# A change to a kernel

A Trainium2 kernel in raw Bass. Each change is traced through the code before it is run; then its result is given, and at the end why.

## The inputs

From the reference program:

~~~python
D_MODEL = 1024
BATCH = 1
SEQ = 512
DEPTH = 1
MIX_WIDTH = D_MODEL
HEAD_DIM = 64
N_HEADS = (MIX_WIDTH // 2) // HEAD_DIM
N_KV_HEADS = 2
ATTN_WIDTH = N_HEADS * HEAD_DIM
KV_WIDTH = N_KV_HEADS * HEAD_DIM
CONV_CH = MIX_WIDTH - ATTN_WIDTH
CONV_GROUPS = CONV_CH // HEAD_DIM
CONV_W = 31
IN_WIDTH = ATTN_WIDTH + 2 * KV_WIDTH + 2 * CONV_CH
Q_BLOCK = 128
GRID_W = 64
ROPE_THETA = 10000.0
ROPE_AXIS_DIM = HEAD_DIM // 2
N_KEYS = 128
N_EXPERTS = N_KEYS * N_KEYS
PEER_HEADS = 8
PEER_DQ = 256
PEER_TOPK = 16
TOKEN_CHUNK = 128
EPS = 1e-6
NORM_EPS = 1e-6
RWKV_HEAD = 64
RWKV_HEADS = D_MODEL // RWKV_HEAD
RWKV_DIM = RWKV_HEADS * RWKV_HEAD
DECAY_LORA = 64
ICLR_LORA = 64
GATE_LORA = 160
GN_EPS = 64e-5
RWKV_SPLIT = (RWKV_DIM, RWKV_DIM, RWKV_DIM, DECAY_LORA, ICLR_LORA, GATE_LORA)
RWKV_COLS = sum(RWKV_SPLIT)
NSA_HEAD = 64
NSA_HEADS = D_MODEL // NSA_HEAD
NSA_GROUPS = 4
NSA_HPG = NSA_HEADS // NSA_GROUPS
NSA_KV = NSA_GROUPS * NSA_HEAD
CMP_BLOCK = 32
SLC_BLOCK = 64
def setup_inputs(seed=0):
    out = dict(first_inputs(seed))
    for name, value in second_inputs(seed + 1).items():
        if name != "x":
            out[name + "_2"] = value
    return out
def setup_inputs(seed=0):
    import zlib
    import numpy as np
    out = dict(_drawn_inputs(seed))
    spreads = {}
    factors = {'q_norm_g': 7.224,
     'k_norm_g': 7.859,
     'conv_ln_b': 3.293,
     'rwkv_ln_b_2': 3.805,
     'cmp_pos_k_2': 8.0,
     'ffn_conv_b_2': 3.555}
    for name, (base, spread) in spreads.items():
        noise = np.random.default_rng([zlib.crc32(name.encode()), seed]).standard_normal(out[name].shape)
        drawn = base * np.exp(spread * noise) if base else spread * noise
        out[name] = __import__('jax').numpy.asarray(drawn.astype(out[name].dtype))
    for name, factor in factors.items():
        out[name] = (out[name] * factor).astype(out[name].dtype)
    return out
~~~

## The kernel

This version passes the check below. Parts that the changes do not touch are left out, as marked.

~~~python
import math
from contextlib import ExitStack
import numpy as np
import concourse.bass as bass
from concourse import mybir
F32 = mybir.dt.float32
BF16 = mybir.dt.bfloat16
U32 = mybir.dt.uint32
ALU = mybir.AluOpType
ACT = mybir.ActivationFunctionType
AX = mybir.AxisListType.X
P = 128
D = 1024
# ... lines 14 to 27 left out
PH, TOPK, NKEYS = 8, 16, 128
GROUP = 4
EARLY = 64
EARLY_PICKING = 48
EARLY_RING = 3
LIVE = GROUP - EARLY // 32
DT = S - P
TCH = 32
# ... lines 36 to 68 left out
class Core:
# ... lines 70 to 74 left out
    def sb(self, name, shape, dt=F32):
        return self.ctx.enter_context(self.nc.sbuf_tensor(name, shape, dt))
# ... lines 77 to 86 left out
    def col(self, name, k, rows=P):
# ... lines 88 to 108 left out
class First:
# ... lines 110 to 112 left out
        rows = run.rows(0)
# ... lines 114 to 119 left out
        rows = self.quarters[q]
# ... lines 121 to 126 left out
        rows, cols = self.quarters[q], slice(0, self.run.width)
        act.wait_ge(self.landed[q], 16 * len(self.run.source(0)))
        act.copy(self.slot.hi[:, rows, cols], self.slot.raw[:, rows, cols]).then_inc(self.high_done, 1)
    def low(self, eng, q):
        rows, cols = self.quarters[q], slice(0, self.run.width)
        eng.wait_ge(self.high_done, q + 1)
        eng.tensor_tensor(self.slot.lo[:, rows, cols], self.slot.raw[:, rows, cols], self.slot.hi[:, rows, cols],
                          ALU.subtract).then_inc(self.low_done, 1)
class TileNorm:
    def __init__(self, k, ctx, name, gain, banks, xn, first=None):
        def sb(part, shape):
            return ctx.enter_context(k.nc.sbuf_tensor(f"{name}_{part}", shape, F32))
# ... lines 139 to 147 left out
    def load(self, sp):
        sp.dma_start(self.row[:], self.k.dram[self.gain].unsqueeze(0).to_broadcast([P, D])).then_inc(self.row_landed, 16)
# ... lines 150 to 154 left out
    def mean(self, dve, t):
        dve.wait_ge(self.squares, t + 1)
        dve.tensor_scalar(self.st[:, 1, t:t + 1], self.st[:, 0, t:t + 1], 1.0 / D, EPS, ALU.mult, ALU.add).then_inc(self.means, 1)
# ... lines 158 to 194 left out
class BankNorm:
    def __init__(self, k, ctx, name, gain, bank, tmp, junk):
        def sb(part, shape):
            return ctx.enter_context(k.nc.sbuf_tensor(f"{name}_{part}", shape, F32))
# ... lines 199 to 204 left out
    def load(self, sp):
        sp.dma_start(self.row[:], self.k.dram[self.gain].unsqueeze(0).to_broadcast([P, D])).then_inc(self.row_landed, 16)
# ... lines 207 to 211 left out
    def mean(self, dve, t):
# ... lines 213 to 216 left out
        dve.tensor_scalar(st[:, 3, t:t + 1], st[:, 2, t:t + 1], 1.0 / D, EPS, ALU.mult, ALU.add).then_inc(self.means, 1)
# ... lines 218 to 244 left out
        self.before, self.enter = before, enter
        self.rows = rows or (lambda local: KD)
        self.sums = sums or (lambda local: (0, True, True))
def stream_product(k, name, runs, slots, first=None, lead=None, tail=None, along=None, beside=None, zeroed=None,
# ... lines 249 to 268 left out
    def wait_low(eng, c):
        if c == 0:
            eng.wait_ge(first.low_done, QS)
        else:
            eng.wait_ge(lo_done, c)
# ... lines 274 to 283 left out
    with nc.Block() as block:
# ... lines 285 to 396 left out
        def _(pe):
            def rows_of_bank(c, j, rows):
                r, local = plan[c]
                xh, xl = r.acts or (k.xh, k.xl)
                _, wh, wl = weights(c)
# ... lines 402 to 523 left out
class StoreTail:
    def __init__(self, k, post):
        self.k, self.post = k, post
        self.stored = k.sem("result_stored")
# ... lines 528 to 544 left out
    def sync(self, sp):
        for t in range(NT):
            sp.wait_ge(self.post.added, 2 * t + 2)
            sp.dma_start(self.k.dram["out"][t * P:(t + 1) * P, :], self.k.x[:, t, :]).then_inc(self.stored, 16)
        sp.wait_ge(self.stored, 16 * NT)
# ... lines 550 to 630 left out
class MixIn:
    def __init__(self, k, ctx, qkv, ag):
        def sb(name, shape):
            return ctx.enter_context(k.nc.sbuf_tensor(name, shape, F32))
# ... lines 635 to 641 left out
        self.loaded = k.sem("mix_loaded")
# ... lines 643 to 648 left out
    def load(self, sp):
        sp.dma_start(self.rope[:], self.k.dram["rope"].rearrange("(t p) c -> p t c", p=P)).then_inc(self.loaded, 16)
        sp.dma_start(self.gains[:], self.k.dram["qk_gains"]).then_inc(self.loaded, 16)
# ... lines 652 to 671 left out
    def rotate_or_gate(self, dve, c, j, bank):
# ... lines 673 to 677 left out
        if t == 0:
            dve.wait_ge(self.qk_root, 1)
            self.link(dve, dve.reciprocal(st[:, 3], st[:, 2]))
            dve.wait_ge(self.loaded, 32)
# ... lines 682 to 698 left out
def mix_heads_and_conv(k, mix, ahead):
    nc, ps = k.nc, k.ps
    qkv, rot, hp, glu_done, rotated = mix.qkv, mix.rot, mix.hp, mix.glu_done, mix.rotated
    with ExitStack() as stage:
        def sb(name, shape, dt=F32):
            return stage.enter_context(nc.sbuf_tensor(name, shape, dt))
# ... lines 705 to 927 left out
class EarlyColumns:
    def __init__(self, k, ctx, rows):
        def sb(name, shape, dt=F32):
            return ctx.enter_context(k.nc.sbuf_tensor(name, shape, dt))
        self.k = k
        self.keys = sb("keys", [P, 2, NKEYS])
# ... lines 934 to 937 left out
        self.ge = sb("early_gelu_columns", [P, 4, DT])
        self.keys_landed = k.sem("pick_loaded")
        self.u_landed = [k.sem(f"early_u_landed{n}") for n in range(4)]
        self.ge_stored = [k.sem(f"early_gelu_stored{n}") for n in range(4)]
        self.u_hi, self.u_lo, self.h_ready, self.ge_done = [
# ... lines 943 to 947 left out
    def load(self, sp, i):
        if i >= EARLY:
            return
        if i >= 4:
            sp.wait_ge(self.u_lo, i - 3)
        sp.dma_start(self.u_raw[:, i % 4], self.k.dram["u"][early_row(i):early_row(i) + 1].rearrange("i p c n -> p (i c) n")
                     ).then_inc(self.u_landed[i % 4], 16)
    def store(self, sp, i):
        sp.wait_ge(self.ge_done, i + 1)
        sp.dma_start(self.k.dram["early_gelu"][:, i, :], self.ge[:, i % 4, :]).then_inc(self.ge_stored[i % 4], 16)
    def low(self, eng, i):
        n = i % EARLY_RING
        eng.wait_ge(self.u_hi, i + 1)
        if i >= EARLY_RING:
            eng.wait_ge(self.h_ready, i - EARLY_RING + 1)
        eng.tensor_tensor(self.ul[:, n], self.u_raw[:, i % 4], self.uh[:, n], ALU.subtract).then_inc(self.u_lo, 1)
    def bank(self, i):
        return 4 + i % 4 if i < EARLY_PICKING else 6 + i % 2
    def dense(self, pe, count):
        for _ in range(count):
            i, m = divmod(self.passed, 3 * KD)
            d, n = divmod(m, 3)
            if m == 0:
                pe.wait_ge(self.u_lo, i + 1)
# ... lines 972 to 976 left out
            ins = pe.matmul(self.k.ps[:, self.bank(i), 0:DT], u[:, i % EARLY_RING, d, :], x[:, d, P:],
# ... lines 978 to 981 left out
    def high(self, act, i):
        if i >= EARLY:
# ... lines 984 to 988 left out
    def gelu(self, act, i):
        act.wait_ge(self.h_ready, i + 1)
        if i >= 4:
            act.wait_ge(self.ge_stored[i % 4], 16 * (i // 4))
        act.activation(self.ge[:, i % 4, :], self.k.ps[:, self.bank(i), 0:DT], ACT.Gelu_apprx_tanh).then_inc(self.ge_done, 1)
PIECES = ((0, 0, 1, 16), (16, 1, 3, 8), (32, 3, 8, 4), (52, 8, 16, 1))
CANDIDATES = 60
def pick_experts(k, pq, sel, rows, early):
    nc, ps = k.nc, k.ps
    NHH = 2 * PH
    with ExitStack() as stage:
        def sb(name, shape, dt=F32):
            return stage.enter_context(nc.sbuf_tensor(name, shape, dt))
        keys, iota16 = early.keys, early.iota16
        sc = sb("key_scores", [P, 2, NHH, NKEYS])
        sc2 = sb("key_scores_rest", [P, NHH, NKEYS])
# ... lines 1005 to 1033 left out
        with nc.Block() as block:
            @block.sync
            def _(sp):
                for i in range(EARLY_PICKING):
                    early.store(sp, i)
                    early.load(sp, i + 4)
            @block.gpsimd
            def _(pool):
                for i in range(EARLY_PICKING + EARLY_RING):
                    early.low(pool, i)
            @block.tensor
            def _(pe):
                pe.wait_ge(early.keys_landed, 32)
# ... lines 1047 to 1063 left out
                for t in range(NT):
                    for n in range(PER_TILE):
                        early.dense(pe, 3 * KD)
# ... lines 1067 to 1071 left out
            def _(act):
                def keep(t):
# ... lines 1074 to 1076 left out
                    for b in range(4):
                        last = act.copy(sc[:, t % 2, 4 * b:4 * b + 4, :],
                                        ps[:, b, :].rearrange("p (h n) -> p h n", n=NKEYS))
                    last.then_inc(kept, 1)
                for i in range(EARLY_RING):
                    early.high(act, i)
                keep(0)
                for t in range(NT):
                    for n in range(PER_TILE):
                        early.gelu(act, PER_TILE * t + n)
                        early.high(act, PER_TILE * t + n + EARLY_RING)
# ... lines 1088 to 1098 left out
            def _(dve):
                dve.wait_ge(early.keys_landed, 32)
# ... lines 1101 to 1115 left out
                def tile(t, slot):
# ... lines 1117 to 1177 left out
                    gate = rows.gates[:] if t == 0 else out[:, slot, 2, :]
                    ins = dve.tensor_tensor(gate.rearrange("p (h k) -> p h k", k=TOPK), ex[:, slot],
                                            tot[:, 1, :].unsqueeze(2).to_broadcast([P, PH, TOPK]), ALU.mult)
                    if t == 0:
                        link(ins)
                        for f in range(2):
                            link(dve.scalar_tensor_tensor(flatf[:, f, :], out[:, slot, f, :], float(NKEYS), out[:, slot, 1 - f, :],
# ... lines 1185 to 1190 left out
class ExpertRows:
    def __init__(self, k, ctx):
        def sb(name, shape, dt=F32):
            return ctx.enter_context(k.nc.sbuf_tensor(name, shape, dt))
        self.u_raw = k.room[:].rearrange("p d s -> p (d s)").rearrange("p (n d c) -> p n d c", n=2 * LIVE, c=P)
        self.u_landed = [k.sem(f"u_landed{j}") for j in range(2 * LIVE)]
        self.v_raw = [part[:].rearrange("p d s -> p (d s)").bitcast(F32)[:, n * D:(n + 1) * D]
                      for part in (k.oah, k.oal) for n in range(GROUP // 2)]
        self.ge_in = sb("gelu_early_rows", [P, 2, GROUP - LIVE, DT])
        self.first = sb("first_tile_normed", [P, D])
        self.index = sb("first_tile_rows", [P, 2, PH * TOPK], U32)
# ... lines 1202 to 1207 stand in the diff
    def load_v(self, k, sp, i, j):
        sp.dma_start(self.v_raw[j], k.dram["v"][bass.ds(i, 1)].rearrange("i p d -> p (i d)")
                     ).then_inc(self.v_landed[j], 16)
    def load_gelu(self, k, sp, g, slot):
        rows = GROUP - LIVE
# ... lines 1213 to 1215 left out
def spread_gates(k, sel, rows, early):
    nc, ps = k.nc, k.ps
    NB = 16
    TI = 2
    QUADS = TCH // 4
    RING = 6
    NBATCH = DT // NB
    PASSES = (EARLY - EARLY_PICKING) * 3 * KD // NBATCH
    def finished(i):
# ... lines 1225 to 1230 stand in the diff
        first = stage.enter_context(nc.sbuf_tensor("one_hot_first", [P, 2, NB // TI, NKEYS, TI], BF16))
# ... lines 1232 to 1238 stand in the diff
        gate_lo = k.sem("gate_lo_ready")
        first_hot = k.sem("first_one_hots_ready")
        second_hot = k.sem("second_one_hots_ready")
# ... lines 1242 to 1244 left out
        stored = [k.sem(f"piece_stored{s}") for s in range(2)]
        with nc.Block() as block:
            @block.sync
            def _(sp):
                sp.dma_start(iota[:], k.dram["iota"]).then_inc(loaded, 16)
                for j in range(GROUP):
                    rows.load_v(k, sp, j, j)
                rows.load_gelu(k, sp, 0, 0)
                def store(c):
# ... lines 1254 to 1271 stand in the diff
                dve.tensor_tensor(sel16[:, 3], sel[:, 2], sel16[:, 2], ALU.subtract).then_inc(gate_lo, 1)
                dve.wait_ge(halves, 2)
                dve.wait_ge(gate_lo, 1)
                row = iota_t[:].unsqueeze(1).to_broadcast([P, NB // TI, NKEYS, TI])
                def picks(which, i):
                    return sel16[:, which, bass.ds(NB * i, NB)].rearrange("p (g t) -> p g t", t=TI
                                 ).unsqueeze(2).to_broadcast([P, NB // TI, NKEYS, TI])
# ... lines 1279 to 1286 left out
                for i in range(NBATCH):
                    batch(i, i % 2, i // 2)
                    for n in finished(i - 2) if i >= 2 else []:
                        if n + EARLY_RING < EARLY:
                            early.low(dve, n + EARLY_RING)
            @block.tensor
            def _(pe):
# ... lines 1294 to 1307 left out
                for i in range(NBATCH):
                    for n in range(4):
                        quad(4 * i + n)
                    early.dense(pe, PASSES)
            @block.scalar
            def _(act):
                act.copy(sel16[:, 2], sel[:, 2]).then_inc(gate_hi, 1)
                act.copy(sel16[:, 0:2], sel[:, 0:2]).then_inc(halves, 1)
                act.wait_ge(loaded, 16)
                act.copy(iota_t[:], iota[:].unsqueeze(2).to_broadcast([P, NKEYS, TI])).then_inc(halves, 1)
                def keep(q):
                    c, n = divmod(q, QUADS)
                    if n == 0 and c >= 2:
                        act.wait_ge(stored[c % 2], 16 * (c // 2))
                    act.wait_ge(spread, 4 * q + 4)
                    act.copy(tab[:, c % 2, :, 4 * n:4 * n + 4].rearrange("p i t -> p t i"),
                             ps[:, q % RING, :].rearrange("p (t i) -> p t i", i=NKEYS)).then_inc(kept, 1)
                for i in range(NBATCH):
                    for n in range(4):
                        keep(4 * i + n)
                    for n in finished(i):
                        early.gelu(act, n)
                        early.high(act, n + EARLY_RING)
def sum_pieces(d):
    at0, end, out = d * DT, (d + 1) * DT, []
    while at0 < end:
        stop = min(end, (at0 // 512 + 1) * 512)
        out.append((at0 // 512, at0 % 512, at0 - d * DT, stop - at0))
        at0 = stop
    return out
def run_experts(k, rows):
    nc, ps = k.nc, k.ps
    NG = NKEYS // GROUP
    SCORE_BANK = 6
    with ExitStack() as stage:
        def sb(name, shape, dt=F32):
# ... lines 1344 to 1360 stand in the diff
        wts = sb("gathered_weights", [P, 2, GROUP])
        g_landed = [k.sem(f"g_landed{s}") for s in range(2)]
        gu_landed = [k.sem(f"gathered_u_landed{j}") for j in range(GROUP)]
        gv_landed = [k.sem(f"gathered_v_landed{j}") for j in range(GROUP)]
        u_hi = k.sem("u_hi_done")
        u_lo = k.sem("u_lo_done")
# ... lines 1367 to 1378 left out
        def first_and_last(eng, body):
            body(0, 0, 0)
            pairs(eng, 1, NG - 1, body)
            body(NG - 1, (NG - 1) % 2, (NG - 1) // 2)
        def is_last(g):
            return isinstance(g, int) and g == NG - 1
# ... lines 1385 to 1390 stand in the diff
                    pool.indirect_dma_start(gu[:, n % GROUP, :], None, u_table,
                                            bass.IndirectOffsetOnAxis(ap=rows.index[:, 0, n:n + 1], axis=0)
                                            ).then_inc(gu_landed[n % GROUP], 16)
                def gather_v(n):
                    pool.indirect_dma_start(gv[:, n % GROUP, :], None, v_table,
# ... lines 1396 to 1401 left out
                for n in range(NKEYS):
                    if n + GROUP < NKEYS:
# ... lines 1404 to 1409 left out
            def _(sp):
                def load(g, slot, turn):
                    if at(g, 2):
                        sp.wait_ge(g_done, GROUP * g - GROUP)
                    sp.dma_start(gate[:, slot].rearrange("p c i t -> p c (i t)"),
# ... lines 1415 to 1418 left out
                    for j in range(GROUP):
                        if j < LIVE and not is_last(g):
                            if at(g, 1):
                                sp.wait_ge(u_lo, LIVE * g + (j - LIVE + 1))
                            rows.load_u(k, sp, g + 1, 1 - slot, j)
# ... lines 1424 to 1429 stand in the diff
                def u_high(g, slot, turn, j):
                    act.wait_ge(u_landed[slot * LIVE + j], 16 * turn + 16)
                    act.copy(uh[:, j], u_raw[:, slot * LIVE + j]).then_inc(u_hi, 1)
                def v_high(g, j):
# ... lines 1434 to 1437 left out
                def group(g, slot, turn):
                    for j in range(GROUP):
                        if j < LIVE:
                            act.wait_ge(h_ready, LIVE * g + (j + 1))
                            if at(g, 1):
                                act.wait_ge(g_done, GROUP * g + (j - 2))
                            act.activation(ge[:, j, :], ps[:, SCORE_BANK + j, 0:DT],
                                           ACT.Gelu_apprx_tanh).then_inc(ge_done, 1)
                        elif not is_last(g):
                            u_high(g + 1, 1 - slot, turn + slot, j - LIVE)
# ... lines 1448 to 1453 left out
                        act.copy(wh[:, j, :], gh[:, j % 2, :]).then_inc(w_hi, 1)
# ... lines 1455 to 1465 left out
            def _(dve):
                def u_low(g, slot, j):
                    dve.wait_ge(u_hi, LIVE * g + (j + 1))
                    dve.tensor_tensor(ul[:, j], u_raw[:, slot * LIVE + j], uh[:, j], ALU.subtract).then_inc(u_lo, 1)
# ... lines 1470 to 1474 left out
                def add_row(g, slot, j):
# ... lines 1476 to 1478 left out
                    dve.scalar_tensor_tensor(k.x[:, 0, :], gv[:, j, :], wts[:, slot, j:j + 1], k.x[:, 0, :], ALU.mult, ALU.add
                                             ).then_inc(added, 1)
                def group(g, slot, turn):
                    for j in range(GROUP):
# ... lines 1483 to 1485 left out
                        dve.tensor_tensor_reduce(prod[:], gu[:, j, :], rows.first[:], 1.0, 0.0, ALU.mult, ALU.add,
# ... lines 1487 to 1491 left out
                        if j < LIVE:
                            dve.wait_ge(ge_done, LIVE * g + (j + 1))
                            src = ge[:, j, :]
                        else:
                            dve.wait_ge(ge_landed[slot], 16 * turn + 16)
                            src = ge_in[:, slot, j - LIVE, :]
                        if at(g, 1) or j >= 2:
                            dve.wait_ge(w_lo, GROUP * g + (j - 1))
                        dve.tensor_tensor(gh[:, j % 2, :].rearrange("p (c t) -> p c t", t=TCH),
                                          src.rearrange("p (c t) -> p c t", t=TCH),
                                          gate[:, slot, :, j, :], ALU.mult).then_inc(g_done, 1)
                        if j >= LIVE and not is_last(g):
                            u_low(g + 1, 1 - slot, j - LIVE)
# ... lines 1505 to 1510 left out
                        dve.tensor_tensor(wl[:, j, :], gh[:, j % 2, :], wh[:, j, :], ALU.subtract).then_inc(w_lo, 1)
# ... lines 1512 to 1518 left out
            def _(pe):
                def score(g, slot, j):
                    pe.wait_ge(u_lo, LIVE * g + (j + 1))
                    if at(g, 1):
                        pe.wait_ge(ge_done, LIVE * g + (j - 1))
                    for d in range(KD):
                        for n, (u, x) in enumerate(((uh, k.xh), (uh, k.xl), (ul, k.xh))):
                            m = pe.matmul(ps[:, SCORE_BANK + j, 0:DT], u[:, j, d, :], x[:, d, P:],
                                          start=(d == 0 and n == 0), stop=(d == KD - 1 and n == 2))
                    m.then_inc(h_ready, 1)
                def weigh(g, j):
# ... lines 1530 to 1533 left out
                    for d in range(KD):
                        cols = slice(d * P, (d + 1) * P)
                        for n, (v, w) in enumerate(((vh, wh), (vh, wl), (vl, wh))):
# ... lines 1537 to 1540 left out
                def group(g, slot, turn):
                    for j in range(GROUP):
                        if j < LIVE:
# ... lines 1544 to 1551 left out
class AfterExperts:
    def __init__(self, k, ctx, norm, first, xn):
        def sb(name, shape):
            return ctx.enter_context(k.nc.sbuf_tensor(name, shape, F32))
        self.k, self.norm, self.first, self.junk = k, norm, first, xn
        self.acc = sb("expert_sums", [P, KD, DT])
        self.row = sb("final_gain_row", [P, D])
# ... lines 1559 to 1563 left out
    def sync(self, sp):
        sp.dma_start(self.row[:], self.k.dram["final_g"].unsqueeze(0).to_broadcast([P, D])).then_inc(self.row_landed, 16)
# ... lines 1566 to 1581 left out
    def mean(self, dve, t):
        dve.wait_ge(self.squares, t + 1)
        dve.tensor_scalar(self.st[:, 1, t:t + 1], self.st[:, 0, t:t + 1], 1.0 / D, EPS, ALU.mult, ALU.add).then_inc(self.means, 1)
# ... lines 1585 to 1682 left out
class GateParts:
    RAW = 3
    def __init__(self, k, ctx, count):
        def sb(name, shape, dt=F32):
            return ctx.enter_context(k.nc.sbuf_tensor(name, shape, dt))
# ... lines 1688 to 1691 left out
        self.stored = [k.sem(f"gate_parts_stored{n}") for n in range(2)]
# ... lines 1693 to 1696 left out
    def load(self, sp, p):
# ... lines 1698 to 1700 left out
        first = RW_COLS + NSA_COLS + half * D + c * P
        sp.dma_start(self.raw[:, p % self.RAW], self.w_in[:, :, first:first + P]).then_inc(self.landed[p % self.RAW], 16)
    def high(self, act, p):
        act.wait_ge(self.landed[p % self.RAW], 16 * (p // self.RAW + 1))
        if p >= 2:
            act.wait_ge(self.stored[p % 2], 16 * (p // 2))
# ... lines 1707 to 1711 left out
    def store(self, sp, p):
        sp.wait_ge(self.w_low, p + 1)
        sp.dma_start(self.k.dram["gate_parts"][p], self.parts[:, p % 2]).then_inc(self.stored[p % 2], 16)
# ... lines 1715 to 1718 left out
    def finish(self, sp):
        for n in range(2):
            sp.wait_ge(self.stored[n], 16 * (self.count // 2))
def block_one(k):
    nc = k.nc
    with ExitStack() as stage:
        qkv = stage.enter_context(nc.sbuf_tensor("qkv_tokens", [P, NT, QKV], F32))
# ... lines 1726 to 1749 left out
    rows = ExpertRows(k, experts)
    with ExitStack() as stage:
        sel = stage.enter_context(nc.sbuf_tensor("picked_columns", [P, 3, DT], F32))
        early = EarlyColumns(k, stage, rows)
# ... lines 1754 to 1778 left out
STAGES = 7
LEVELS = range(1, STAGES)
CHUNKS = range(NT)
def rwkv_names():
# ... lines 1783 to 1789 left out
    return {
# ... lines 1791 to 1796 left out
        "rest": {
            "scalar": ["gate", "tok0", "tok1", "tok2"],
            "vector": ["bonus", "factors"] + halves,
            "tensor": ["gate", "bonus", "turned0", "gram1", "turned1", "gram0", "gram2", "turned2"],
# ... lines 1801 to 1823 left out
class RwkvSteps:
    def __init__(self, eng, engine, sems):
        self.eng, self.engine, self.sems = eng, engine, sems
# ... lines 1827 to 1829 left out
    def done(self, part, ins, name="-", hold=False):
# ... lines 1831 to 1834 left out
        if hold:
            self.eng.wait_ge(self.sems[part, self.engine], len(names) * self.tile[part] + self.n[part])
    def wait(self, part, engine, j, name):
        if j >= 0:
            names = RW_NAMES[part][engine]
            self.eng.wait_ge(self.sems[part, engine], len(names) * j + names.index(name) + 1)
# ... lines 1841 to 1845 left out
    before = DENSE_BEGIN + sum(DENSE_AT) * i + sum(DENSE_AT[:slot])
# ... lines 1847 to 1849 left out
class RwkvTables:
    def __init__(self, k, ctx):
        def sb(name, shape, dt=F32):
            return ctx.enter_context(k.nc.sbuf_tensor(name, shape, dt))
# ... lines 1854 to 1856 left out
        self.levels = sb("level_masks", [P, STAGES - 2, P])
        self.loaded = k.sem("rw_loaded")
    def load(self, k, sp):
        parts = [(self.ones_h[:], k.dram["head_ones"]), (self.tri[:], k.dram["tri_masks"]),
                 (self.pair[:], k.dram["pair_mask"]), (self.levels[:], k.dram["level_masks"])]
        for dst, src in parts:
            sp.dma_start(dst, src).then_inc(self.loaded, 16)
def rwkv_heads(k, low_z, oh, ol, tables, shared, nsa_out):
# ... lines 1865 to 1869 left out
    with ExitStack() as stage:
        def sb(name, shape, dt=F32):
            return stage.enter_context(nc.sbuf_tensor(name, shape, dt))
        ones_h, tri, pair = tables.ones_h, tables.tri, tables.pair
        ones = sb("scan_ones", [P, P])
        masks = sb("level_masks_16", [P, STAGES - 2, P], BF16)
# ... lines 1876 to 1941 left out
        loaded = tables.loaded
# ... lines 1943 to 1948 left out
        stored = [k.sem(f"rw_gates_stored{n}") for n in range(2)]
# ... lines 1950 to 1952 left out
        cleared, cleared_late, eyed, masked = [k.sem(f"rw_{n}") for n in ("cleared", "cleared_late", "eye_ready", "masks_ready")]
        sems = {(part, e): k.sem(f"rw_{part}_{e}") for part in RW_NAMES for e in RW_NAMES[part]}
        LAST = KD
        with nc.Block() as block:
            @block.sync
            def _(sp):
# ... lines 1959 to 1980 left out
                def store_gate(p):
                    sp.wait_ge(evicted, p + 1)
                    sp.dma_start(k.dram["gate_logits"][p], logits[:, p % 2, :]).then_inc(stored[p % 2], 16)
# ... lines 1984 to 1987 left out
                tables.load(k, sp)
# ... lines 1989 to 2016 left out
                for n in range(2):
                    sp.wait_ge(stored[n], 24 * KD)
            @block.gpsimd
            def _(pool):
# ... lines 2021 to 2027 left out
                def start_inverse(i):
                    steps.begin("invert", i)
                    if i == 0:
                        pool.wait_ge(eyed, 1)
# ... lines 2032 to 2035 left out
                def keys(j):
# ... lines 2037 to 2042 left out
                    if j == 0:
                        pool.wait_ge(loaded, 64)
# ... lines 2045 to 2077 left out
                for q in range(KD):
                    pool.wait_ge(w_high, q + 1)
                    pool.tensor_tensor(parts[:, (2 * KD + q) % 3, 1], raw[:, q % 2], parts[:, (2 * KD + q) % 3, 0],
                                       ALU.subtract).then_inc(w_low, 1)
# ... lines 2082 to 2090 stand in the diff
                def first(*a, **kw):
                    steps.done("first", *a, **kw)
                def rest(*a, **kw):
                    steps.done("rest", *a, **kw)
# ... lines 2095 to 2160 left out
                def masked_gram(i, s):
                    if s == 1 and i == 0:
                        dve.wait_ge(masked, 1)
# ... lines 2164 to 2167 left out
                    invert(dve.tensor_tensor(LTm[:, s % 2].rearrange("p h l m t -> p (h l m) t"),
                                             LT[:].rearrange("p h l m t -> p (h l m) t"),
                                             masks[:, s - 1, :].unsqueeze(1).to_broadcast([P, 4 * NCH, P]), ALU.mult), f"mask{s}")
# ... lines 2171 to 2232 left out
                def gated(j):
                    steps.wait("rest", "scalar", j, "gate")
                    end(dve.tensor_tensor(o[:], o[:], gate3[:, j % 3, :], ALU.mult), "out")
                def low_part(j):
# ... lines 2237 to 2242 stand in the diff
                decayed_b(0)
                decayed_a(0)
                low_of_gram(0)
                dve.wait_ge(cleared, 2)
                dve.wait_ge(cleared_late, 1)
                for i in range(KD):
# ... lines 2249 to 2253 left out
                    for s in LEVELS:
# ... lines 2255 to 2269 left out
                        if s == 6 and ended:
                            gated(i - 2)
# ... lines 2272 to 2301 left out
                def finish(j):
# ... lines 2303 to 2307 left out
                    gated(j)
# ... lines 2309 to 2332 left out
                def out_chunk(c):
# ... lines 2334 to 2340 left out
                    if c == 0:
                        steps.wait("rest", "scalar", j, "gate")
# ... lines 2343 to 2353 left out
            def _(act):
# ... lines 2355 to 2396 left out
                def gate(j):
                    steps.begin("rest", j)
                    steps.wait("rest", "tensor", j, "gate")
                    steps.wait("finish", "vector", j - 3, "out")
                    rest(act.copy(gate3[:, j % 3, :], ps[:, SMALL, :]), "gate")
# ... lines 2402 to 2457 left out
                def gate_out(p):
                    act.wait_ge(multiplied, p + 1)
                    if p >= 2:
                        act.wait_ge(stored[p % 2], 16 * (p // 2))
# ... lines 2462 to 2480 left out
                for i in range(KD):
                    more, chained, ended = i + 1 < KD, i >= 1, i >= 2
                    gate(i)
# ... lines 2484 to 2557 left out
                    if what == 1 and c >= 1:
                        high_chunk(c - 1)
                high_chunk(NCH - 1)
            @block.tensor
# ... lines 2562 to 2568 stand in the diff
                    steps.done("rest", *a)
                def invert(*a):
                    steps.done("invert", *a)
                def gate(j):
# ... lines 2573 to 2578 left out
                    rest(pe.matmul(ps[:, SMALL, :], wj2[0:32, j % 2, 2, :], low_z[0:32, 2, :], start=False, stop=True), "gate")
                def bonus(j):
                    steps.wait("first", "gpsimd", j, "ones_rk")
                    steps.wait("rest", "scalar", j, "gate")
# ... lines 2583 to 2600 left out
                def norm(j):
# ... lines 2602 to 2604 left out
                    if j == 0:
                        pe.wait_ge(loaded, 64)
# ... lines 2607 to 2653 left out
                def low_gram(i):
# ... lines 2655 to 2657 left out
                    for c in range(NCH):
                        cols = slice(c * P, (c + 1) * P)
                        for h in range(2):
                            rows = slice(h * HD, (h + 1) * HD)
                            ins = pe.matmul(ps[:, bank_xt(h, i % 2), cols], bt[rows, cols], at2[rows, i % 2, cols], start=True, stop=True)
# ... lines 2663 to 2668 stand in the diff
                        pe.matmul(ps[:, bank_x(h, i % 2), :], eye[:, 1, 0, :], eye[:, 1].rearrange("p m t -> p (m t)"), start=True, stop=False)
                        for m in range(NCH):
                            for l in range(2):
                                pe.matmul(ps[:, bank_x(h, i % 2), m * P:(m + 1) * P], W3[:, h, l, xt, m, :], eye[:, 0, 0, :],
# ... lines 2673 to 2780 left out
                for i in range(KD):
                    more, chained, ended = i + 1 < KD, i >= 1, i >= 2
                    gate(i)
# ... lines 2784 to 2841 left out
class RwkvIn:
    def __init__(self, k, oah, oal):
        self.k = k
        self.wh, self.wl = (oah[:].rearrange("p d s -> p (d s)").rearrange(
# ... lines 2846 to 2849 left out
        self.stored = [k.sem(f"z_stored{n}") for n in range(3)]
# ... lines 2851 to 2854 left out
    def more_room(self, ctx):
        def sb(name, shape):
            return ctx.enter_context(self.k.nc.sbuf_tensor(name, shape, F32))
# ... lines 2858 to 2869 left out
    def store(self, sp, p):
        sp.wait_ge(self.mixed, p + 1)
        rows = slice(0, self.width(p))
        sp.dma_start(self.k.dram["z"][p, rows], self.zout[rows, p % 3, :]).then_inc(self.stored[p % 3], 16)
    def high(self, act, p):
# ... lines 2875 to 2878 left out
        act.copy(self.wh[:, p % 2, :, cols], self.raw[p % 3][:, :, cols]).then_inc(self.w_high, 1)
    def low(self, pool, p):
        pool.wait_ge(self.w_high, p + 1)
        cols = slice(0, self.width(p))
        pool.tensor_tensor(self.wl[:, p % 2, :, cols], self.raw[p % 3][:, :, cols], self.wh[:, p % 2, :, cols],
                           ALU.subtract).then_inc(self.w_low, 1)
    def dense(self, pe, count):
        for _ in range(count):
# ... lines 2887 to 2892 left out
            w, x = ((self.wh, self.k.xh), (self.wh, self.k.xl), (self.wl, self.k.xh))[n]
# ... lines 2894 to 2905 left out
        rows = slice(0, self.width(p))
        act.activation(self.shifted_z[rows, p % 2, 1:], self.k.ps[rows, self.bank(p), :], ACT.Copy,
                       scale=self.k.cols[rows, mu + p:mu + p + 1]).then_inc(self.moved, 1)
    def mix(self, dve, p):
        dve.wait_ge(self.moved, p + 1)
        if p >= 3:
            dve.wait_ge(self.stored[p % 3], 16 * (p // 3))
        rows = slice(0, self.width(p))
# ... lines 2914 to 2916 left out
class CompressWeights:
    def __init__(self, k, ctx, ob):
        self.w1 = ob[:].rearrange("p t d -> p (t d)").rearrange("p (n j h) -> p n j h", n=2, h=P)
        self.w2 = ctx.enter_context(k.nc.sbuf_tensor("cmp_w2", [P, 2, 2, HD], F32))
        self.pos = ctx.enter_context(k.nc.sbuf_tensor("cmp_pos", [P, 2, CMP_BLOCK // 2], F32))
        self.landed = [k.sem(f"cmp_w1_landed{n}") for n in range(2)]
        self.loaded = k.sem("cmp_loaded")
    def load(self, k, sp):
        sp.dma_start(self.pos[:], k.dram["cmp_pos"]).then_inc(self.loaded, 16)
        for n, name in enumerate(("cmp_w1_k", "cmp_w1_v")):
            sp.dma_start(self.w1[:, n], k.dram[name].rearrange("(j p) h -> p j h", p=P)).then_inc(self.landed[n], 16)
        for n, name in enumerate(("cmp_w2_k", "cmp_w2_v")):
            for half in range(2):
                sp.dma_start(self.w2[:, n, half, :], k.dram[name]).then_inc(self.loaded, 16)
# ... lines 2931 to 3008 left out
def nsa_compress(k, ckv, kc, vblk, cw, ri, tables):
# ... lines 3010 to 3014 left out
    with ExitStack() as stage:
        def sb(name, shape):
            return stage.enter_context(nc.sbuf_tensor(name, shape, F32))
# ... lines 3018 to 3023 left out
        with nc.Block() as block:
            @block.sync
            def _(sp):
                ri.load(sp, 2)
                ri.load(sp, 3)
                sp.dma_start(tables.tabs[:], k.dram["cmp_tables"]).then_inc(tables.landed, 16)
# ... lines 3030 to 3046 left out
            def _(pe):
                pe.wait_ge(cw.loaded, 80)
# ... lines 3049 to 3115 left out
def nsa_compressed_attention(k, q, kc, vblk, gl, gates, ob, ri, tables, alibi):
    nc, ps = k.nc, k.ps
    H = NSA_HEADS
    with ExitStack() as stage:
        def sb(name, shape):
            return stage.enter_context(nc.sbuf_tensor(name, shape, F32))
# ... lines 3122 to 3128 left out
        gated = k.sem("nsa_gates")
        summed = k.sem("cmpatt_summed")
        with nc.Block() as block:
# ... lines 3132 to 3175 left out
            def _(dve):
                dve.wait_ge(tables.landed, 16)
# ... lines 3178 to 3182 left out
                dve.wait_ge(gated, 1)
# ... lines 3184 to 3209 left out
            def _(act):
                act.activation(gates[:], gl[:], ACT.Sigmoid).then_inc(gated, 1)
# ... lines 3212 to 3224 left out
def nsa_causal_and_rwkv_in(k, q, ks, kw, v, gates, ob, ri, ali):
# ... lines 3226 to 3235 left out
    with ExitStack() as stage:
        def sb(name, shape, dt=F32):
            return stage.enter_context(nc.sbuf_tensor(name, shape, dt))
# ... lines 3239 to 3253 left out
        with nc.Block() as block:
            @block.sync
            def _(sp):
# ... lines 3257 to 3260 left out
                for n in range(3):
                    sp.wait_ge(ri.stored[n], 16 * (NP // 3))
# ... lines 3263 to 3398 left out
def nsa_out_to_parts(k, ob, hi, lo):
    nc, ps = k.nc, k.ps
    turned, high, low, stored = [k.sem(f"nsa_out_{s}") for s in ("turned", "high", "low", "stored")]
    with nc.Block() as block:
        @block.sync
        def _(sp):
            for d in range(0, KD, 2):
                for n, part in enumerate((hi, lo)):
                    sp.wait_ge((high, low)[n], d + 2)
                    sp.dma_start(k.dram["nsa_parts"][:, n, d:d + 2], part[:, d:d + 2, :]).then_inc(stored, 16)
            sp.wait_ge(stored, 16 * KD)
# ... lines 3410 to 3458 left out
        self.k, self.zin, self.acc, self.sil, self.prod, self.ph, self.pl = k, zin, acc, sil, prod, ph, pl
# ... lines 3460 to 3498 left out
def branches_to_end(k):
    with ExitStack() as stage:
        def sb(name, shape, dt=F32):
            return stage.enter_context(k.nc.sbuf_tensor(name, shape, dt))
# ... lines 3503 to 3505 left out
        prod = sb("ffn_prod", [P, 2, S])
# ... lines 3507 to 3554 left out
def block_two(k):
    with ExitStack() as mixing:
        def sb(name, shape, dt=F32, stage=mixing):
            return stage.enter_context(k.nc.sbuf_tensor(name, shape, dt))
# ... lines 3559 to 3585 left out
        with ExitStack() as stage:
            low_z = sb("z_low_rank", [P, RZ - 3 * KD, S], F32, stage)
            tables = RwkvTables(k, stage)
# ... lines 3589 to 3598 left out
def second_tables():
# ... lines 3600 to 3603 left out
    levels = np.zeros((P, STAGES - 2, P), np.float32)
# ... lines 3605 to 3674 left out
def kernel(**inputs):
# ... lines 3676 to 3681 left out
    dram["gates"] = nc.dram_tensor("gate_tables", (DT // TCH, NKEYS, NKEYS, TCH), F32, kind="Internal").ap()
# ... lines 3683 to 3692 left out
~~~

## The check

Each version is built for the chip and then run in the instruction-level simulator with its race detector on. The run must end, and the outputs must be finite and agree with the reference within bounds. A version can fail by a data race, a semaphore race, a deadlock, NaN or inf, wrong values, a read of memory that it has not written, or a refusal by the build. The simulator fills memory that was never written with NaN and refuses most reads of bytes that still belong to an earlier tile.

## Change 1, to the kernel above

~~~diff
--- before.py
+++ after.py
@@ -1202,6 +1202,11 @@
         self.gates = sb("first_tile_gates", [P, PH * TOPK])
         self.v_landed = [k.sem(f"v_landed{j}") for j in range(GROUP)]
         self.ge_landed = [k.sem(f"gelu_landed{s}") for s in range(2)]
+    def wait_stored(self, eng):
+        for n in range(4):
+            eng.wait_ge(self.gelu_stored[n], 16 * (EARLY // 4))
+        for n in range(2):
+            eng.wait_ge(self.tables_stored[n], 16 * (DT // TCH // 2))
     def load_u(self, k, sp, g, slot, j):
         sp.dma_start(self.u_raw[:, slot * LIVE + j], k.dram["u"][bass.ds(GROUP * g + j, 1)].rearrange("i p c n -> p (i c) n")
                      ).then_inc(self.u_landed[slot * LIVE + j], 16)
@@ -1225,6 +1230,7 @@
         return [EARLY_PICKING + n for n in range(EARLY - EARLY_PICKING)
                 if PASSES * i < 3 * KD * (n + 1) <= PASSES * (i + 1)]
     with ExitStack() as stage:
+        tab = stage.enter_context(nc.sbuf_tensor("gate_piece", [P, 2, NKEYS, TCH], F32))
         iota = stage.enter_context(nc.sbuf_tensor("iota", [P, NKEYS], F32))
         iota_t = stage.enter_context(nc.sbuf_tensor("iota_tokens", [P, NKEYS, TI], BF16))
         sel16 = stage.enter_context(nc.sbuf_tensor("picked_16", [P, 4, DT], BF16))
@@ -1232,7 +1238,6 @@
         second = stage.enter_context(nc.sbuf_tensor("one_hot_second", [P, 2, NB // TI, NKEYS, TI], BF16))
         g_hi = stage.enter_context(nc.sbuf_tensor("one_hot_gated_hi", [P, 2, NB // TI, NKEYS, TI], BF16))
         g_lo = stage.enter_context(nc.sbuf_tensor("one_hot_gated_lo", [P, 2, NB // TI, NKEYS, TI], BF16))
-        tab = stage.enter_context(nc.sbuf_tensor("gate_piece", [P, 2, NKEYS, TCH], F32))
         loaded = k.sem("spread_loaded")
         halves = k.sem("picked_as_16")
         gate_hi = k.sem("gate_hi_ready")
@@ -1254,18 +1259,16 @@
                     sp.wait_ge(kept, QUADS * c + QUADS)
                     sp.dma_start(k.dram["gates"][c], tab[:, c % 2]).then_inc(stored[c % 2], 16)
                 for i in range(NBATCH):
+                    if i == NBATCH - 2:
+                        sp.wait_ge(early.u_lo, EARLY - 4 + LIVE)
+                        for j in range(LIVE):
+                            rows.load_u(k, sp, 0, 0, j)
                     for n in finished(i):
                         early.store(sp, n)
                         early.load(sp, n + 4)
                     if (i + 1) % (TCH // NB) == 0:
                         store((i + 1) // (TCH // NB) - 1)
-                sp.wait_ge(early.u_lo, EARLY)
-                for j in range(LIVE):
-                    rows.load_u(k, sp, 0, 0, j)
-                for n in range(4):
-                    sp.wait_ge(early.ge_stored[n], 16 * (EARLY // 4))
-                for s in range(2):
-                    sp.wait_ge(stored[s], 16 * (DT // TCH // 2))
+                rows.tables_stored, rows.gelu_stored = stored, early.ge_stored
             @block.vector
             def _(dve):
                 dve.wait_ge(gate_hi, 1)
@@ -1344,17 +1347,17 @@
             return stage.enter_context(nc.sbuf_tensor(name, shape, dt))
         u_raw, u_landed = rows.u_raw, rows.u_landed
         v_raw, ge_in, v_landed, ge_landed = rows.v_raw, rows.ge_in, rows.v_landed, rows.ge_landed
+        gu = sb("gathered_u", [P, GROUP, D])
+        gate = sb("gate_group", [P, 2, DT // TCH, GROUP, TCH])
+        gh = sb("gated", [P, 2, DT])
+        wh = sb("gated_hi", [P, GROUP, DT], BF16)
+        wl = sb("gated_lo", [P, GROUP, DT], BF16)
+        gv = sb("gathered_v", [P, GROUP, D])
         uh = sb("u_hi", [P, LIVE, KD, P], BF16)
         ul = sb("u_lo", [P, LIVE, KD, P], BF16)
         vh = sb("v_hi", [P, GROUP, D], BF16)
         vl = sb("v_lo", [P, GROUP, D], BF16)
-        gate = sb("gate_group", [P, 2, DT // TCH, GROUP, TCH])
         ge = sb("gelu", [P, 2, DT])
-        gh = sb("gated", [P, 2, DT])
-        wh = sb("gated_hi", [P, GROUP, DT], BF16)
-        wl = sb("gated_lo", [P, GROUP, DT], BF16)
-        gu = sb("gathered_u", [P, GROUP, D])
-        gv = sb("gathered_v", [P, GROUP, D])
         prod = sb("gathered_product", [P, D])
         dots = sb("gathered_dots", [P, 2, GROUP])
         gel = sb("gathered_gelu", [P, 2, GROUP])
@@ -1385,6 +1388,7 @@
         with nc.Block() as block:
             @block.gpsimd
             def _(pool):
+                rows.wait_stored(pool)
                 u_table = k.dram["u_rows"]
                 v_table = k.dram["v"].rearrange("i p d -> (i p) d")
                 def gather_u(n):
@@ -1424,6 +1428,7 @@
                         if at(g, 1):
                             sp.wait_ge(v_lo, GROUP * g + (j - GROUP + 1))
                             rows.load_v(k, sp, GROUP * g + j, j)
+                rows.wait_stored(sp)
                 first_and_last(sp, load)
             @block.scalar
             def _(act):
@@ -2082,9 +2087,7 @@
             @block.vector
             def _(dve):
                 steps = RwkvSteps(dve, "vector", sems)
-                dve.wait_ge(loaded, 64)
                 dve.wait_ge(cleared, 1)
-                dve.tensor_copy(masks[:], tables.levels[:]).then_inc(masked, 1)
                 dve.tensor_copy(eye[:, 0], k.ident[:].unsqueeze(1).to_broadcast([P, NCH, P])).then_inc(eyed, 1)
                 def mark(n):
                     dve.memset(marks[:, n:n + 1], 0.0)
@@ -2237,6 +2240,8 @@
                     steps.wait("finish", "scalar", j, "out_hi")
                     end(dve.tensor_tensor(ol[:, j, :], o[:], oh[:, j, :], ALU.subtract), "out_lo", hold=True)
                 scan(0)
+                dve.wait_ge(loaded, 64)
+                dve.tensor_copy(masks[:], tables.levels[:]).then_inc(masked, 1)
                 norms(0)
                 unit_keys_and_sums(0)
                 rated_keys(0)
@@ -2562,7 +2567,6 @@
             def _(pe):
                 steps = RwkvSteps(pe, "tensor", sems)
                 pe.wait_ge(squashed, 1)
-                pe.wait_ge(eyed, 1)
                 def first(*a):
                     steps.done("first", *a)
                 def rest(*a):
@@ -2663,6 +2667,8 @@
                             if c == NCH - 1:
                                 invert(ins, f"lt{h}")
                 def first_inverse(i):
+                    if i == 0:
+                        pe.wait_ge(eyed, 1)
                     steps.wait("invert", "vector", i, "first")
                     xt = xt_at(i % 2)
                     for h in range(2):
~~~

### Trace

1. Hunks in order.
   - `ExpertRows.wait_stored` is new. It waits on four `gelu_stored` and two `tables_stored` semaphores.
   - `tab` in `spread_gates` moves from last to first allocation of that stage.
   - The sync stream of `spread_gates` issues `load_u` for slots 0 and 1 at `i == NBATCH - 2`, behind `u_lo`. It drops its final waits on `ge_stored` and `stored`.
   - `run_experts` allocates `gu, gate, gh, wh, wl, gv` first, then `uh, ul, vh, vl, ge`.
   - Pool and SP call `wait_stored` at the start of their `run_experts` streams.
   - In `rwkv_heads`, the DVE `loaded` wait and the `masks` copy move behind `scan(0)`. The PE `eyed` wait moves into `first_inverse(0)`.

2. Do the new names exist before use? `rows.tables_stored, rows.gelu_stored = stored, early.ge_stored` stands in the sync body of `spread_gates`, which is traced before `run_experts` builds its block. The names are bound in time.

3. Are the thresholds reachable? Early columns 0..63 are stored round four semaphores, 16 columns each, so each reaches 256. The wait is `16 * (EARLY // 4)` = 256. DT = 512 - 128 = 384 and TCH = 32 give 12 pieces, six per semaphore, so 96. The wait is `16 * (12 // 2)` = 96. Both are final totals, so no partial fill can meet them.

4. Is `load_u` early enough to hit a live slot? LIVE = 4 - 64//32 = 2, so the wait is `u_lo >= 62`. It writes `rows.u_raw` slots 0 and 1. Early columns use slot `i % 4`, and the last users of slots 0 and 1 are columns 60 and 61. `low` waits `u_hi >= i + 1` and increments `u_lo`, so 62 covers both the ACT read and the DVE read of column 61. The definition of `early.u_raw` is left out; four slots of 4096 bytes match `rows.u_raw`. The slots are free.

5. Can SP block for ever at `i = 22`? NBATCH = 24 and PASSES = 16*24//24 = 16.
   - First trips: `finished(0)` is empty, `finished(1)` = [48], `finished(2)` = [49].
   - Middle: column 58 finishes where 256 < 264 <= 272, at i = 16, so DVE calls `low(61)` at trip 18.
   - Last: columns 62 and 63 finish at 22 and 23.
   
   By i = 21 SP has issued piece 10 and the store of column 61. For c = 11, `keep` needs `stored[1] >= 80`, which is pieces 1, 3, 5, 7 and 9, the last issued at i = 19. Nothing that leads to `u_lo = 62` needs a store SP still withholds. No cycle.

6. What is still in flight when the `spread_gates` block ends? At i = 23 SP issues the store of column 63 and `store(11)`, a DMA that reads `tab[:, 1]`. Nothing in that stream now waits for them. The Trainium skill's DMA page says completion is known only from the full semaphore count, and that DMAs are not ordered by their queue. So the earlier-issued `load_u`, and its `u_landed`, say nothing about piece 11.

7. Which new buffers lie on those bytes? Counting from the end of `rows`, per partition, in the `spread_gates` phase:
   - `sel` 3*384*4 = 4608.
   - `keys` 2*128*4 = 1024.
   - The pick iota is left out; call it e.
   - Early `uh` and `ul`, ring of 3, each 3*8*128*2 = 6144. Their allocation lines are left out, the shape follows from `u[:, i % EARLY_RING, d, :]`.
   - Early `ge` 4*384*4 = 6144, at 17920+e..24064+e.
   - `tab` 2*128*32*4 = 32768, at 24064+e..56832+e. Its slot 1 is 40448+e..56832+e.

8. The `run_experts` stage, from the same base if the hidden caller lines put nothing between:
   - `gu` 16384: 0..16384
   - `gate` 2*12*4*32*4 = 12288: ..28672
   - `gh` 3072: ..31744
   - `wh` 3072: ..34816
   - `wl` 3072: ..37888
   - `gv` 16384: ..54272
   - `uh` 2*1024*2 = 4096: 54272..58368
   - `ul` from 58368, then `vh`, `vl`, `ge`.

   The six front buffers stop at 54272, but `tab[:, 1]` runs to 56832+e. `uh[:, 0]` is 54272..56320, wholly inside the tail of `tab[:, 1]`. `uh[:, 1]` overlaps by 512+e bytes more.

9. Does each front buffer have an order? `gu` and `gv` are gathered by Pool behind `wait_stored(pool)`. `gate` is loaded by SP behind `wait_stored(sp)`. `gh` is the product of `gate`, and `wh` and `wl` derive from `gh`. Those are closed by the data chain.

10. Does `uh` have one? `u_high(0, 0, 0, j)` reads `act.wait_ge(u_landed[slot * LIVE + j], 16 * turn + 16)`, then `act.copy(uh[:, j], ...)`. `u_landed[0]` comes from the `load_u` issued at i = 22, before `store(11)` was issued. ACT has no printed call of `wait_stored`. A barrier at the block's end would show that SP issued the store, not that it finished reading. So an ACT write to 54272..56320 meets a DMA read of the same bytes with nothing between. Part of the ACT stream is left out (1434-1437, 1448-1453, 1455-1465), and the diff adds no wait there.

11. DRAM reads: `gates` and `early_gelu` are read by the SP `load` behind `wait_stored(sp)`. Group 0's gelu rows are columns 0 and 1, stored in the pick block. Ordered as far as printed.

12. RWKV masks: the only printed reader is the DVE `masked_gram`, which waits `masked` at s = 1, i = 0, later than the moved copy. Pool's `keys(0)` and PE's `norm(0)` have their own `loaded >= 64`. `eyed` is raised without `loaded` now, so Pool is only released sooner. The body of `scan` is left out.

13. PE `eyed`: `first_inverse(0)` waits before its matmuls on `eye`. No earlier printed PE line reads `eye`; `low_gram` reads `bt` and `at2`.

14. Weighing. The counts, the `u_lo` threshold and the RWKV moves hold. The place that does not is the space under `tab`: the ordered buffers cover 54272 bytes while `tab` ends at least at 56832, and `uh` is written by ACT with no wait on piece 11's store. This rests on the early rings being allocated in that stage and on an unshifted base. The forecast is an unordered write against the outstanding DMA read.

Verdict before the run: it fails with a data race (chance of passing: 36 in 100).

### Result

The version read memory that it had not written, or went out of bounds.

~~~text
RuntimeError: Attempt to read data for sbuf tensor gate_piece (id: 85) accessed memory that's potentially conflicting with
  - u_hi (line 1347, 
~~~

## Trying a fix

Step 10 found this fault, on the bytes of step 8. The cut message names `gate_piece`, which is `tab` (`store(11)` reads it), and `u_hi`, allocated through line 1347, which is `uh`. ACT needs `wait_stored` before its first write; its wait also covers later-allocated buffers fed through `uh`.

~~~diff
--- before.py
+++ after.py
@@ -1433,4 +1433,5 @@
             @block.scalar
             def _(act):
+                rows.wait_stored(act)
                 def u_high(g, slot, turn, j):
                     act.wait_ge(u_landed[slot * LIVE + j], 16 * turn + 16)
~~~

ACT now waits for 256 on each `gelu_stored` and 96 on each `tables_stored`, final totals that need nothing from `run_experts`, so no new cycle arises. `uh` is then written after `store(11)` has finished, and `ul` follows through `u_hi`. No space total changes. The remaining risk is a hidden first write on DVE, or an RWKV reader in left-out lines that relied on a moved wait. Chance of passing: 77 in 100.

The patched version passed the check.

The run confirms that the wait on ACT cures the fault; it was not run on a chip. The call waits on all six semaphores, while `uh` needs the total of `tables_stored[1]`: `rows.tables_stored[1]` at 96 is a narrower place to mend, not run. That narrower choice rests on the addresses of step 8, which depend on left-out allocation lines; the message itself confirms only that `gate_piece` and `u_hi` share bytes. What is given up is overlap of the first `u_high` with the outstanding stores; the early `load_u` and the deferred SP and Pool waits stay.

## Why change 1 failed

The deciding rule is from the Trainium skill's page on DMA: only the full semaphore count shows that a DMA is done, and DMAs are not ordered among themselves, so the landing of `load_u` proves nothing of `store(11)`, which was issued after it. Before the change, the final `stored` waits of the sync stream in `spread_gates` protected these bytes. A chip could store overwritten gate values too; not run.

The trace in hindsight. Steps 6 to 10 reached the buffers, the outstanding store and the unguarded copy on ACT. What failed is the verdict drawn from 14: the unordered write is real, but the class of a data race was chosen for it without checking that the race detector would speak first.

What would have shown otherwise: `tab` belongs to the `ExitStack` of `spread_gates`, closed before `run_experts` allocates `uh`. The two accesses are to different tensors on reused bytes, and the check states that the simulator refuses most reads of bytes that still belong to an earlier tile, which shows that it tracks who owns the bytes. That class was never weighed against a data race.

Step 6 also named the outstanding transfers too narrowly: the stores of columns 60 to 62 and of piece 10 have no final wait in that stream either. Those bytes lie under the front buffers, so the finding is unchanged.

To carry over. When a DMA's final wait is moved past the end of an allocation scope, add up the reused bytes and check that every new tensor over the DMA's source or destination has its first write ordered after that wait, directly or through a chain of waits. If one does not, this checker may report a conflict between two tensors, as here, instead of a plain data race.
